# A change to a kernel

A Trainium2 kernel in Tile for eight cores. Each change is traced through the code before it is run; then its result is given, and at the end why.

## The inputs

From the reference program:

~~~python
D_MODEL = 1024
BATCH = 1
SEQ = 256
DEPTH = 1
SB_HEAD_DIM = 64
SB_WIDTH = D_MODEL
SB_HEADS = SB_WIDTH // SB_HEAD_DIM
QUERY_BLOCK = 128
ML_HEADS = 4
ML_WIDTH = D_MODEL
ML_HEAD_DIM = ML_WIDTH // ML_HEADS
ML_CHUNK = 64
CONV_WIDTH = 4
N_EXPERTS = 32
TOP_K = 4
D_FF = D_MODEL
SWIGLU_LIMIT = 7.0
SWIGLU_ALPHA = 1.702
MOE_BLOCK = 128
N_MOD = 6
EPS = 1e-6
IN_SPLIT = (SB_WIDTH, SB_WIDTH, SB_WIDTH, 2 * ML_WIDTH, ML_WIDTH, ML_WIDTH, ML_HEADS, ML_HEADS, D_MODEL, D_MODEL)
N_IN = 3 * SB_WIDTH + 4 * ML_WIDTH + 2 * ML_HEADS + 2 * D_MODEL
kernel_name = "hybrid_stickbreak_mlstm_moe_adaln"
_drawn_inputs = setup_float32
def setup_float32(seed: int = 0) -> dict:
    key = jax.random.key(0)
    ks = jax.random.split(key, 24)
    f32 = jnp.float32
    nrm = lambda k, shape, s: jax.random.normal(k, shape, f32) * s
    return {
        "x": nrm(ks[0], (BATCH, SEQ, D_MODEL), 1.0),
        "c": nrm(ks[1], (BATCH, D_MODEL), 1.0),
        "ada_w": nrm(ks[2], (DEPTH, D_MODEL, N_MOD * D_MODEL), 0.2 * D_MODEL ** -0.5),
        "ada_b": nrm(ks[3], (DEPTH, N_MOD * D_MODEL), 0.02),
        "norm1_g": 1.0 + nrm(ks[4], (DEPTH, D_MODEL), 0.02),
        "w_in": nrm(ks[5], (DEPTH, D_MODEL, N_IN), D_MODEL ** -0.5),
        "conv_w": nrm(ks[6], (DEPTH, CONV_WIDTH, 2 * ML_WIDTH), CONV_WIDTH ** -0.5),
        "conv_b": nrm(ks[7], (DEPTH, 2 * ML_WIDTH), 0.02),
        "ml_b_i": nrm(ks[8], (DEPTH, ML_HEADS), 0.1),
        "ml_b_f": jnp.broadcast_to(jnp.linspace(3.0, 6.0, ML_HEADS, dtype=f32), (DEPTH, ML_HEADS))
                   + nrm(ks[9], (DEPTH, ML_HEADS), 0.1),
        "ml_norm_g": 1.0 + nrm(ks[10], (DEPTH, ML_WIDTH), 0.02),
        "w_branch_a": nrm(ks[11], (DEPTH, SB_WIDTH, D_MODEL), SB_WIDTH ** -0.5),
        "w_branch_b": nrm(ks[12], (DEPTH, ML_WIDTH, D_MODEL), ML_WIDTH ** -0.5),
        "w_out": nrm(ks[13], (DEPTH, D_MODEL, D_MODEL), D_MODEL ** -0.5),
        "norm2_g": 1.0 + nrm(ks[14], (DEPTH, D_MODEL), 0.02),
        "router_w": nrm(ks[15], (DEPTH, D_MODEL, N_EXPERTS), D_MODEL ** -0.5),
        "router_b": nrm(ks[16], (DEPTH, N_EXPERTS), 0.01),
        "expert_w1": nrm(ks[17], (DEPTH, N_EXPERTS, D_MODEL, 2 * D_FF), D_MODEL ** -0.5),
        "expert_b1": nrm(ks[18], (DEPTH, N_EXPERTS, 2 * D_FF), 0.01),
        "expert_w2": nrm(ks[19], (DEPTH, N_EXPERTS, D_FF, D_MODEL), D_FF ** -0.5),
        "expert_b2": nrm(ks[20], (DEPTH, N_EXPERTS, D_MODEL), 0.01),
        "final_g": 1.0 + nrm(ks[21], (D_MODEL,), 0.02),
    }
def setup_float32(seed=0):
    import zlib
    import numpy as np
    out = dict(_drawn_inputs(seed))
    spreads = {}
    factors = {'ada_b': 3.565,
     'norm1_g': 8.0,
     'conv_w': 3.561,
     'conv_b': 200.0,
     'ml_b_i': 200.0,
     'ml_b_f': 3.798,
     'ml_norm_g': 8.0,
     'norm2_g': 8.0,
     'router_b': 8.0,
     'expert_b1': 31.096,
     'expert_b2': 64.0,
     'final_g': 20.906}
    for name, (base, spread) in spreads.items():
        noise = np.random.default_rng([zlib.crc32(name.encode()), seed]).standard_normal(out[name].shape)
        drawn = base * np.exp(spread * noise) if base else spread * noise
        out[name] = jnp.asarray(drawn.astype(out[name].dtype))
    for name, factor in factors.items():
        out[name] = (out[name] * factor).astype(out[name].dtype)
    return out
def setup_inputs():
    return {k: jnp.asarray(v).astype(jnp.bfloat16) for k, v in setup_float32(0).items()}
~~~

## The kernel

This version passes the check below. Parts that the changes do not touch are left out, as marked.

~~~python
from concourse import mybir
import concourse.bass as bass
BF = mybir.dt.bfloat16
F = mybir.dt.float32
ALU = mybir.AluOpType
ACTF = mybir.ActivationFunctionType
G8 = [list(range(8))]
EPS = 1e-6
CAP = 64
DEPTH = 4
NRING = 14
def input_shard_spec():
    ax = ("core_a", "core_b", "hbm")
    return {
        "ada_w": (None, None, ax),
        "expert_w1": (None, ax, None, None),
        "expert_w2": (None, ax, None, None),
        "expert_b1": (None, ax, None),
        "expert_b2": (None, ax, None),
        "w_out": (None, ("core_a", "core_b"), None),
        "ml_norm_g": (None, ("core_a", "core_b")),
    }
def kernel(tc, ins, outs):
    nc = tc.nc
    V, A, P, T, S = nc.vector, nc.scalar, nc.gpsimd, nc.tensor, nc.sync
    pida = nc.partition_id()
    pid = pida
    hd = pid // 2
    up = pid % 2
    hv, pidv = hd, pid
# ... lines 31 to 34 left out
    with sbp as sb, ringp as ring, wkp as wk, psp as ps:
        nps = [0]
        def bank(name, dt=F, n=512, parts=128):
            return ps.tile([parts, n], dt, name=name, tag="bank")
        def t(name, shape, dt=F, tag=None):
            return sb.tile(shape, dt, name=name, tag=tag or name)
        def slot(name, shape, dt=BF):
            return ring.tile(shape, dt, name=name, tag="ring")
        x2v = ins["x"][0]
        rows = t("rows", [86, 128], BF)
        c8 = t("c8", [8, 128], BF)
        xt = t("xt", [128, 2, 1024], BF, "s1")
        for b in range(2):
            A.dma_start(out=xt[:, b], in_=x2v[b * 128:(b + 1) * 128, :])
        S.dma_start(out=c8[:], in_=ins["c"][0, :].rearrange("(k p) -> k p", p=128))
        adaw = []
        for j in range(2):
            w = slot(f"adaw{j}", [128, 4, 768])
            S.dma_start(out=w[:], in_=ins["ada_w"][0, j * 512:(j + 1) * 512].rearrange("(k p) f -> p k f", p=128))
            adaw.append(w)
        A.dma_start(out=rows[0:48, :], in_=ins["ada_b"][0, :].rearrange("(k p) -> k p", p=128))
        A.dma_start(out=rows[48:56, :], in_=ins["norm1_g"][0, :].rearrange("(k p) -> k p", p=128))
        A.dma_start(out=rows[56:64, :], in_=ins["norm2_g"][0, :].rearrange("(k p) -> k p", p=128))
        A.dma_start(out=rows[84:86, :], in_=ins["ml_norm_g"][0, :].rearrange("(k p) -> k p", p=128))
        for j in range(2):
            A.dma_start(out=rows[64 + 8 * j:72 + 8 * j, :], in_=ins["conv_w"][0, :, bass.ds(hd * 256 + j * 1024, 256)].rearrange("t (c p) -> t c p", p=128))
        for j in range(2):
            A.dma_start(out=rows[80 + 2 * j:82 + 2 * j, :], in_=ins["conv_b"][0, bass.ds(hd * 256 + j * 1024, 256)].rearrange("(c p) -> c p", p=128))
        win = ins["w_in"][0].rearrange("(k p) f -> p k f", p=128)
        SYNC = mybir.DependencyInfo(mybir.DependencyClass.Sync, mybir.DependencyReason.DATA)
        dmas = []
        def big(dst, src):
            h = dst.shape[1] // 2
            for i in range(2):
                d = S.dma_start(out=dst[:, i * h:(i + 1) * h], in_=src[:, i * h:(i + 1) * h])
                if len(dmas) >= DEPTH:
                    tc.add_manual_dep(d.ins, dmas[-DEPTH].ins.name, SYNC, reason="throttle")
                dmas.append(d)
        WQ = slot("WQ", [128, 8, 512])
        WV = slot("WV", [128, 8, 512])
        WX = slot("WX", [128, 8, 512])
        WD = slot("WD", [128, 4096])
        yall = slot("yall", [128, 8, 2, 256])
        wq, wkk = WQ[:, :, 0:256], WQ[:, :, 256:512]
        wv, wg = WV[:, :, 0:256], WV[:, :, 256:512]
        wx, wo = WX[:, :, 0:256], WX[:, :, 256:512]
        wout, wo2 = WD[:, 0:2048].rearrange("p (c f) -> p c f", c=2), WD[:, 2048:4096].rearrange("p (c f) -> p c f", c=2)
        def wload(dst, off):
            big(dst, win[:, :, bass.ds(off, 256)])
        u3 = hd * 256 + up * 3072
        wload(wq, u3)
        wload(wkk, u3 + 1024)
        wif = t("wif", [128, 8, 8], BF)
        S.dma_start(out=wif[:], in_=win[:, :, 7168:7176])
        bif = t("bif", [33, 4], BF)
        S.dma_start(out=bif[0:1, :], in_=ins["ml_b_i"][0:1, :])
        S.dma_start(out=bif[32:33, :], in_=ins["ml_b_f"][0:1, :])
        wload(wv, u3 + 2048)
        wload(wg, hd * 256 + up * 1024 + 7176)
        big(wout, ins["w_out"][0].rearrange("(c p) f -> p c f", p=128))
        rw = t("rw", [128, 8, 32], BF)
        S.dma_start(out=rw[:], in_=ins["router_w"][0].rearrange("(k p) e -> p k e", p=128))
        rb = t("rb", [1, 32], BF)
        S.dma_start(out=rb[:], in_=ins["router_b"][0:1, :])
        xo = t("xo", [128, 256], BF)
        for q in range(4):
            S.dma_start(out=xo[q * 32:(q + 1) * 32, :], in_=x2v[bass.ds(pid * 32, 32), q * 256:(q + 1) * 256])
        fgr = t("fgr", [4, 256], BF)
        S.dma_start(out=fgr[:], in_=ins["final_g"][:].rearrange("(q f) -> q f", q=4))
        b1 = t("b1", [128, 2048], BF)
        w1c, w2c = {}, {}
        def load_expert(e):
            for c in range(4):
                w = ring.tile([128, 8, 2, 256], BF, name=f"w1_{e}_{c}", tag="ring")
                for g in range(2):
                    big(w[:, :, g, :], ins["expert_w1"][0, e].rearrange("(k p) (g c f) -> g c p k f", p=128, g=2, c=4)[g, c])
                w1c[e, c] = w
            for c in range(2):
                if e == 3:
                    w = ring.tile([128, 2, 8, 256], BF, name=f"w2_{e}_{c}", tag="ring")
                    for g in range(2):
                        big(w[:, g], ins["expert_w2"][0, e].rearrange("(k p) (q f) -> q p k f", p=128, q=4)[2 * c + g])
                    w2c[e, c] = w
                    continue
                w = ring.tile([128, 4, 1024], BF, name=f"w2_{e}_{c}", tag="ring")
                for g in range(2):
                    big(w[:, 2 * g:2 * g + 2, :], ins["expert_w2"][0, e].rearrange("(c k p) f -> c p k f", p=128, c=4)[2 * c + g])
                w2c[e, c] = w
        def memset(eng, name, shape, dt, val):
            z = t(name, shape, dt)
            eng.memset(z[:], val)
            return z
        def asel(out, in_, pattern, op, fill, base, cm):
            P.affine_select(out=out, in_=in_, pattern=pattern, compare_op=op, fill=fill, base=base, channel_multiplier=cm)
        onesb = memset(V, "onesb", [128, 128], BF, 1.0)
        onesf = memset(V, "onesf", [128, 256], F, 1.0)
        identb = t("identb", [128, 128], BF)
# ... lines 132 to 157 left out
        iot = t("iot", [128, CAP], F)
        P.iota(iot[:], pattern=[[1, CAP]], base=-1000, channel_multiplier=0, allow_small_or_imprecise_dtypes=True)
        nhalf = memset(V, "nhalf", [128, 2], F, -0.5)
        P.memset(b1[:], 0.0)
        S.dma_start(out=b1[0:4, :], in_=ins["expert_b1"][0])
        b2 = t("b2", [4, 1024], BF)
        S.dma_start(out=b2[:], in_=ins["expert_b2"][0])
        cps = bank("cps", BF, 1024)
        T.transpose(cps[:, 96:104], c8[:], identb[0:8, 0:8])
        cc = t("cc", [128, 8])
        V.tensor_copy(cc[:], cps[:, 96:104])
        cc = cc[:]
        thc = t("thc", [128, 8])
        A.activation(thc[:], cc, ACTF.Tanh, scale=0.5)
        sc = t("sc", [128, 8])
        V.tensor_scalar(sc[:], thc[:], 0.5, 0.5, op0=ALU.mult, op1=ALU.add)
        V.tensor_tensor(sc[:], sc[:], cc, op=ALU.mult)
        chl = t("chl", [128, 8, 2], BF)
        V.tensor_copy(chl[:, :, 0], sc[:])
        V.tensor_tensor(chl[:, :, 1], sc[:], chl[:, :, 0], op=ALU.subtract)
        cps2 = bank("cps2", BF, 1024)
        T.transpose(cps2[:, 0:86], rows[:], identb[0:86, 0:86])
        cols = t("cols", [128, 86])
        V.tensor_copy(cols[:], cps2[:, 0:86])
        mps = bank("mps")
        for j in range(6):
            for k in range(8):
# ... lines 185 to 189 left out
            (r,) = co.sems
            inc = co.remote_dma_broadcast_einops(modg[:], mymod[:], remote_sem=r, repeat="R p f -> S p R f")
            co.wait_inc(r, inc, acquire=[modg[:]])
        ssq = t("ssq", [128, 2])
        for b in range(2):
            sq = t(f"sq{b}", [128, 1024], BF, f"g{b}")
            if b:
                V.tensor_tensor_reduce(sq[:], xt[:, b, :], xt[:, b, :], 1.0, 0.0, ALU.mult, ALU.add, ssq[:, b:b + 1])
            else:
                A.activation(sq[:], xt[:, b, :], ACTF.Square, accum_out=ssq[:, b:b + 1])
        ms = t("ms", [128, 2])
# ... lines 201 to 205 left out
        for b in range(2):
            V.tensor_scalar(dgh[:, b], identf[:], rst[:, b:b + 1], None, op0=ALU.mult)
            V.scalar_tensor_tensor(dgl[:, b], identf[:], rst[:, b:b + 1], dgh[:, b], op0=ALU.mult, op1=ALU.subtract)
        wdiag = t("wdiag", [128, 20, 128], BF, "s6")
        for i in range(20):
            V.tensor_scalar(wdiag[:, i, :], identb[:], cols[:, 64 + i:65 + i], None, op0=ALU.mult)
        xnp = []
        for k2 in range(4):
            xp = bank(f"xp{k2}")
            n = 0
            for k in (2 * k2, 2 * k2 + 1):
                for b in range(2):
                    for dg in (dgh, dgl):
                        T.matmul(xp[:, (k % 2) * 256 + b * 128:(k % 2) * 256 + b * 128 + 128], xt[:, b, k * 128:(k + 1) * 128], dg[:, b], start=(n == 0), stop=(n == 7), skip_group_check=True)
                        n += 1
            xnp.append(xp)
        xn = [xnp[k // 2][:, (k % 2) * 256:(k % 2 + 1) * 256] for k in range(8)]
        mod = t("mod", [128, 48])
        V.tensor_tensor(mod[:], modg[:].rearrange("p r f -> p (r f)"), cols[:, 0:48], op=ALU.add)
        A1 = t("A1", [128, 8])
        V.scalar_tensor_tensor(A1[:], mod[:, 8:16], 1.0, cols[:, 48:56], op0=ALU.add, op1=ALU.mult)
        hh = t("hh", [128, 8, 256], BF, "s3")
        hl = t("hl", [128, 8, 256], BF, "s2")
        for k in range(8):
            if k % 2:
                V.tensor_scalar(hh[:, k, :], xn[k], A1[:, k:k + 1], mod[:, k:k + 1], op0=ALU.mult, op1=ALU.add)
            else:
                A.activation(hh[:, k, :], xn[k], ACTF.Identity, scale=A1[:, k:k + 1], bias=mod[:, k:k + 1])
        mrp = bank("mrp")
        T.transpose(mrp[0:8, 0:128], mod[:, 16:24], identf[:])
        T.transpose(mrp[0:8, 128:256], mod[:, 40:48], identf[:])
        mrow = t("mrow", [8, 256])
        V.tensor_scalar(mrow[:, 0:128], mrp[0:8, 0:128], 0.5, None, op0=ALU.mult)
        V.tensor_copy(mrow[:, 128:256], mrp[0:8, 128:256])
        def projT(dst, w, c, lo=False):
            n = 16 if lo else 8
            for i in range(n):
                k = i // 2 if lo else i
                hx = hl if (lo and i % 2) else hh
                T.matmul(dst, w[:, k, c * 128:(c + 1) * 128], hx[:, k, :], start=(i == 0), stop=(i == n - 1))
        def projV(dst):
            for b in range(2):
                for k in range(8):
                    T.matmul(dst[:, b * 256:(b + 1) * 256], hh[:, k, b * 128:(b + 1) * 128], wv[:, k, :], start=(k == 0), stop=(k == 7))
        yab = t("yab", [128, 2, 256], BF)
        vsb = t("vsb", [128, 2, 256], BF)
        def after(b_, a_):
            tc.add_manual_dep(b_.ins, a_.ins.name, mybir.DependencyInfo(mybir.DependencyClass.NoSync, mybir.DependencyReason.SCHED_ONLY), reason="order")
        thg = t("thg", [128, 512], F)
        gps_ = {}
        def early_prep():
            gp = bank("gp")
            gps_[0] = gp
            for c in range(2):
                projT(gp[:, c * 256:(c + 1) * 256], wg, c)
            for j in range(2):
                gb_ = bank("gb_")
                for k in range(4):
                    T.matmul(gb_[:, k * 128:(k + 1) * 128], selr[:, j * 4 + k, :], mrow[:, 0:128], start=True, stop=True)
                V.tensor_tensor(wo2[:, :, j * 512:(j + 1) * 512], wout[:, :, j * 512:(j + 1) * 512], gb_[:].unsqueeze(1).broadcast_to([128, 2, 512]), op=ALU.mult)
        def gate_tanh():
            A.activation(thg[:], gps_[0][:], ACTF.Tanh, scale=0.5)
        def attention():
# ... lines 269 to 274 left out
            for k in range(8):
                h3 = wk.tile([128, 256], F, name="h3")
# ... lines 277 to 286 left out
            for c in range(2):
# ... lines 288 to 295 left out
                k3s.append(k3)
            V.tensor_copy(vsb[:].rearrange("p b f -> p (b f)"), vps[:])
            yps = [bank(f"yp{c}") for c in range(2)]
            zt = {}
            for c in range(2):
                q3, k3 = q3s[c], k3s[c]
                z2 = [bank(f"z{c}{hx}") for hx in range(2)]
                for ko, lo_, hi_ in ((0, 0, 256), (128, 256, 384)):
                    for hx in range(2):
                        sl = slice(hx * 64, hx * 64 + 64)
                        T.matmul(z2[hx][:, lo_:hi_], k3[sl, ko:ko + 128], q3[sl, ko:256], start=(ko == 0), stop=False, skip_group_check=True)
                for hx in range(2):
                    z = z2[hx]
                    T.matmul(z[:, 0:128], identb[:], negm[:], start=False, stop=False, skip_group_check=True)
                    T.matmul(z[:, 256:384], identb[:], negm[:], start=False, stop=False, skip_group_check=True)
                    sph = t(f"sph{c}{hx}", [128, 384], BF, f"a{2 * c + hx}")
                    A.activation(sph[:], z[:, 0:384], ACTF.Softplus)
                    spz = t(f"spz{c}{hx}", [128, 384], F, f"g{2 * c + hx}")
                    last = A.activation(spz[:], z[:, 0:384], ACTF.Softplus)
                    spl = wk.tile([128, 384], BF, name="spl")
                    V.tensor_tensor(spl[:], spz[:], sph[:], op=ALU.subtract)
                    for sp_ in (sph, spl):
                        T.matmul(z[:, 0:256], ntri[:], sp_[:, 0:256], start=False, stop=False, skip_group_check=True)
                        T.matmul(z[:, 128:256], negone[:], sp_[:, 256:384], start=False, stop=False, skip_group_check=True)
                        T.matmul(z[:, 256:384], ntri[:], sp_[:, 256:384], start=False, stop=sp_ is spl, skip_group_check=True)
                    zs.append((c, hx, z, yps[c]))
            early_prep()
            pre2 = t("pre2", [1, 2])
            ex0 = A.activation(pre2[:], onesf[0:1, 0:2], ACTF.Exp)
            after(ex0, last)
            for c, hx, z, yp in zs:
                aT = t(f"aT{c}{hx}", [128, 384], BF, f"g{2 * c + hx}")
                after(A.activation(aT[:], z[:, 0:384], ACTF.Exp), ex0)
                sl = slice(hx * 64, hx * 64 + 64)
# ... lines 330 to 336 left out
        def mlstm():
            A.dma_start(out=wo, in_=win[:, :, bass.ds(hd * 256 + 6144, 256)])
            A.dma_start(out=wx, in_=ins["w_branch_b"][0, :, bass.ds(hd * 256, 256)].rearrange("(k p) f -> p k f", p=128))
            wsel = memset(V, "wsel", [128, 8, 33], BF, 0.0)
            V.tensor_copy(wsel[:, :, 0:1], wif[:, :, bass.ds(hv, 1)])
            V.tensor_copy(wsel[:, :, 32:33], wif[:, :, bass.ds(hv + 4, 1)])
            gps = bank("gps")
            for k in range(8):
                T.matmul(gps[0:33, 0:256], wsel[:, k, :], hh[:, k, :], start=(k == 0), stop=(k == 7))
            cps_ = []
            for n_, w in enumerate((wq, wkk)):
                cp = bank(f"cp{n_}")
                for c in range(2):
                    projT(cp[:, c * 256:(c + 1) * 256], w, c)
                cps_.append(cp)
            bff = t("bff", [33, 2])
            V.tensor_scalar(bff[32:33, 0:1], bif[32:33, bass.ds(hv, 1)], -1.0, None, op0=ALU.mult)
            V.tensor_copy(bff[0:1, 0:1], bif[0:1, bass.ds(hv, 1)])
            spf = t("spf", [1, 256])
            A.activation(spf[:], gps[32:33, 0:256], ACTF.Softplus, scale=-1.0, bias=bff[32:33, 0:1])
            nB = t("nB", [1, 256])
            V.tensor_tensor_scan(nB[:], onesf[0:1, :], spf[:], 0.0, op0=ALU.mult, op1=ALU.add)
# ... lines 359 to 383 left out
            for n_, (w, c0) in enumerate(((wq, 0), (wkk, 8))):
# ... lines 385 to 388 left out
                else:
                    A.copy(cs[:].rearrange("p c t -> p (c t)"), cp[:])
                dst = t(f"mqk{n_}", [128, 2, 256], BF, f"a{2 + n_}")
                cv = bank(f"cv{n_}")
                for c in range(2):
                    o = cv[:, c * 256:(c + 1) * 256]
                    T.matmul(o, wdiag[:, c0 + 6 + c, :], cs[:, c, :], start=(c == 0), stop=False, skip_group_check=True)
                    T.matmul(o, wdiag[:, 16 + 2 * n_ + c, :], onesb2[:], start=False, stop=False, skip_group_check=True)
                    for tap in (2, 1, 0):
                        d = 3 - tap
                        T.matmul(o[:, d:256], wdiag[:, c0 + 2 * tap + c, :], cs[:, c, 0:256 - d], start=False, stop=(tap == 0 and c == 1), skip_group_check=True)
                th = t(f"th{n_}", [128, 512], F, f"g{3 if n_ else 0}")
                A.activation(th[:], cv[:], ACTF.Tanh, scale=0.5)
                V.scalar_tensor_tensor(dst[:].rearrange("p c t -> p (c t)"), th[:], 1.0, cv[:], op0=ALU.add, op1=ALU.mult)
                qks.append(dst)
            mq, mk = qks
            vps = bank("vps2")
            projV(vps)
            A.copy(vsb[:].rearrange("p b f -> p (b f)"), vps[:])
            sps = bank("sps")
            for c in range(2):
                T.matmul(sps[:, 0:256], mk[:, c, 0:128], mq[:, c, :], start=(c == 0), stop=False, skip_group_check=True)
            for c in range(2):
                T.matmul(sps[:, 256:384], mk[:, c, 128:256], mq[:, c, 128:256], start=False, stop=(c == 1), skip_group_check=True)
            ST = t("ST", [128, 384], BF, "zb0")
# ... lines 414 to 422 left out
            nsq = t("nsq", [128, 512], BF, "zb1")
            A.activation(nsq[:], num[:], ACTF.Square)
            for b in range(2):
                for c in range(2):
                    T.matmul(dps[:, 2 + b:3 + b], nsq[:, c * 256 + b * 128:c * 256 + b * 128 + 128], onesq[:, 0:1], start=False, stop=(b == 1 and c == 1), skip_group_check=True)
            op_ = bank("op_")
            for c in range(2):
                projT(op_[:, c * 256:(c + 1) * 256], wo, c)
            tho = t("tho", [128, 512], F, "g0")
            A.activation(tho[:], op_[:], ACTF.Tanh, scale=0.5)
            dab = t("dab", [128, 2])
            A.activation(dab[:], dps[:, 0:2], ACTF.Abs)
            V.tensor_tensor(dab[:], dab[:], emt[:], op=ALU.max)
            dsq = t("dsq", [128, 2])
# ... lines 437 to 441 left out
            for b in range(2):
                dg = wk.tile([128, 128], F, name="dg")
                V.tensor_scalar(dg[:], identf[:], rh[:, b:b + 1], None, op0=ALU.mult)
                T.matmul(rhb[:, b * 128:(b + 1) * 128], onesf[:, 0:128], dg[:], start=True, stop=True)
            ngh = t("ngh", [128, 2])
            V.tensor_scalar(ngh[:], cols[:, 84:86], 0.5, None, op0=ALU.mult)
            rhs_ = t("rhs_", [128, 256], F, "d0")
            A.copy(rhs_[:], rhb[:, 0:256])
            V.scalar_tensor_tensor(tho[:], tho[:], 1.0, num[:], op0=ALU.add, op1=ALU.mult)
            for c in range(2):
                V.scalar_tensor_tensor(yab[:, c, :], tho[:, c * 256:(c + 1) * 256], ngh[:, c:c + 1], rhs_[:], op0=ALU.mult, op1=ALU.mult)
        onesq = memset(V, "onesq", [128, 128], BF, 1.0 / 256)
        onesb2 = memset(V, "onesb2", [128, 256], BF, 1.0)
        with tc.If(up < 1) as cmp:
            attention()
        with cmp.Else():
            mlstm()
            early_prep()
            gate_tanh()
        with tc.collective(replica_groups=G8, shared_outs=[yall[:]], sems=1) as co:
            (r,) = co.sems
            inc = co.remote_dma_broadcast_einops(yall[:], yab[:], remote_sem=r, repeat="R p c f -> S p R c f")
            co.wait_inc(r, inc, acquire=[yall[:]])
        ysel = t("ysel", [128, 4, 512], BF, "s2")
        yav = yall[:].rearrange("p (h u) c t -> p h u (c t)", u=2)
        for i in range(2):
            (A.copy if i else V.tensor_copy)(ysel[:, 2 * i:2 * i + 2, :], yav[:, 2 * i:2 * i + 2, bass.ds(up, 1), :].rearrange("p h u t -> p (h u) t"))
        mp = bank("mp")
        for c in range(2):
            for k in range(8):
                T.matmul(mp[:, c * 256:(c + 1) * 256], wx[:, k, c * 128:(c + 1) * 128], ysel[:, k // 2, (k % 2) * 256:(k % 2 + 1) * 256], start=(k == 0), stop=(k == 7))
        mT = t("mT", [128, 2, 2, 128], BF)
        for c in range(2):
# ... lines 475 to 488 left out
        def late_prep():
# ... lines 490 to 494 left out
            for j in range(2):
                gb2 = bank("gb2")
                for k in range(4):
                    T.matmul(gb2[:, k * 128:(k + 1) * 128], selr[:, j * 4 + k, :], mrow[:, 128:256], start=True, stop=True)
                A.copy(g2f[:, j * 512:(j + 1) * 512], gb2[:])
            V.tensor_tensor(b2[:], b2[:], g2f[0:4, :], op=ALU.mult)
            A2 = t("A2", [128, 8])
            V.scalar_tensor_tensor(A2[:], mod[:, 32:40], 1.0, cols[:, 56:64], op0=ALU.add, op1=ALU.mult)
            rwf = t("rwf", [128, 8, 32], F, "a1")
            rwh = t("rwh", [128, 8, 64], BF, "a2")
            rw3 = t("rw3", [128, 8, 32], F, "a0")
            V.tensor_copy(rw3[:], rw[:])
            V.tensor_tensor(rwf[:], rw3[:], A2[:].unsqueeze(2).broadcast_to([128, 8, 32]), op=ALU.mult)
            V.tensor_copy(rwh[:, :, 0:32], rwf[:])
# ... lines 509 to 523 left out
        gq, g2f, A2, rwh, rbb = late_prep()
# ... lines 525 to 528 left out
        V.tensor_tensor(x2[:], xr[:, 0:256], xo[:], op=ALU.add)
        def rms_scale(xx, name, toks=False):
            sqs = t(name + "q", [128, 256], F, "d1")
            s1 = t(name + "s", [128, 1])
# ... lines 533 to 600 left out
        for k in range(8):
# ... lines 602 to 604 left out
            if k % 2:
                A.activation(hg[:, k, :], g_[:, 0:4 * CAP], ACTF.Identity, scale=A2[:, k:k + 1], bias=mod[:, 24 + k:25 + k])
            else:
                V.tensor_scalar(hg[:, k, :], g_[:, 0:4 * CAP], A2[:, k:k + 1], mod[:, 24 + k:25 + k], op0=ALU.mult, op1=ALU.add)
        for e in range(4):
            load_expert(e)
        def prep_combine():
            Wh = t("Wh", [128, 2, 4])
            V.tensor_scalar(Wh[:], Wo[:], 0.5, None, op0=ALU.mult)
            SW = t("SW", [128, 2, 4, 2, CAP], BF, "g0")
            for b in range(2):
                for d in range(2):
                    V.tensor_tensor(SW[:, b, :, d, :], Sm[:, b], Wh[:, b].unsqueeze(2).broadcast_to([128, 4, CAP]), op=ALU.mult)
            SWT = t("SWT", [128, 2, 4, 128], BF, "g1")
            for b in range(2):
                sp2 = bank("sp2", BF, 1024)
                for e in range(4):
                    T.transpose(sp2[:, e * 128:(e + 1) * 128], SW[:, b, e].rearrange("p d n -> p (d n)"), identb[:])
                V.tensor_copy(SWT[:, b].rearrange("p e t -> p (e t)"), sp2[:, 0:512])
            wtp = bank("wtp")
            for b in range(2):
                T.transpose(wtp[0:4, b * 128:(b + 1) * 128], Wo[:, b, :], identf[:])
            WT4 = t("WT4", [4, 2, 128], BF)
            V.tensor_copy(WT4[:].rearrange("p b t -> p (b t)"), wtp[0:4, 0:256])
            acc = [[bank(f"acc{b}{j}") for j in range(2)] for b in range(2)]
            for b in range(2):
                for j in range(2):
                    T.matmul(acc[b][j][:], WT4[:, b, :], b2[:, j * 512:(j + 1) * 512], start=True, stop=False, skip_group_check=True)
            return SWT, acc
        for e in range(4):
            act = wk.tile([128, 8, CAP], BF, name="act")
            xe = hg[:, :, e * CAP:(e + 1) * CAP]
            for c in range(4):
# ... lines 638 to 646 left out
                gt = wk.tile([128, n], F, name="gt")
                V.tensor_scalar(gt[:], gl[:, 0:n], 7.0, None, op0=ALU.min)
                tg = wk.tile([128, n], F, name="tg")
                A.activation(tg[:], gt[:], ACTF.Tanh, scale=0.851)
                lt = wk.tile([128, n], F, name="lt")
# ... lines 652 to 662 left out
            ys = wk.tile([128, 512], BF, name="ys")
# ... lines 664 to 670 left out
        with tc.collective(replica_groups=G8, shared_outs=[ra2[:]], sems=4) as co:
            incs = []
            for q in range(4):
# ... lines 674 to 678 left out
                yz = wk.tile([128, 256], BF, name="yz")
# ... lines 680 to 713 left out
~~~

## The check

Each version is built for the chip and then run in the instruction-level simulator with its race detector on. The run must end, and the outputs must be finite and agree with the reference within bounds. A version can fail by a data race, a semaphore race, a deadlock, NaN or inf, wrong values, a read of memory that it has not written, or a refusal by the build. The simulator fills memory that was never written with NaN and refuses most reads of bytes that still belong to an earlier tile. Tile gives a tile its slot at its first write; tiles of one tag take their slots in the order in which the code first writes them, while other ready work may be reordered; a deadlock over slots is found when the kernel is built.

## Change 1, to the kernel above

~~~diff
--- before.py
+++ after.py
@@ -41,25 +41,22 @@
         def slot(name, shape, dt=BF):
             return ring.tile(shape, dt, name=name, tag="ring")
         x2v = ins["x"][0]
-        rows = t("rows", [86, 128], BF)
+        rows = t("rows", [56, 128], BF)
+        rows2 = t("rows2", [10, 128], BF)
+        cwb = t("cwb", [10, 256], BF)
         c8 = t("c8", [8, 128], BF)
         xt = t("xt", [128, 2, 1024], BF, "s1")
-        for b in range(2):
-            A.dma_start(out=xt[:, b], in_=x2v[b * 128:(b + 1) * 128, :])
+        A.dma_start(out=xt[:], in_=x2v.rearrange("(b p) d -> p b d", p=128))
         S.dma_start(out=c8[:], in_=ins["c"][0, :].rearrange("(k p) -> k p", p=128))
         adaw = []
         for j in range(2):
             w = slot(f"adaw{j}", [128, 4, 768])
             S.dma_start(out=w[:], in_=ins["ada_w"][0, j * 512:(j + 1) * 512].rearrange("(k p) f -> p k f", p=128))
             adaw.append(w)
-        A.dma_start(out=rows[0:48, :], in_=ins["ada_b"][0, :].rearrange("(k p) -> k p", p=128))
-        A.dma_start(out=rows[48:56, :], in_=ins["norm1_g"][0, :].rearrange("(k p) -> k p", p=128))
-        A.dma_start(out=rows[56:64, :], in_=ins["norm2_g"][0, :].rearrange("(k p) -> k p", p=128))
-        A.dma_start(out=rows[84:86, :], in_=ins["ml_norm_g"][0, :].rearrange("(k p) -> k p", p=128))
+        S.dma_start(out=rows[0:48, :], in_=ins["ada_b"][0, :].rearrange("(k p) -> k p", p=128))
+        S.dma_start(out=rows[48:56, :], in_=ins["norm1_g"][0, :].rearrange("(k p) -> k p", p=128))
         for j in range(2):
-            A.dma_start(out=rows[64 + 8 * j:72 + 8 * j, :], in_=ins["conv_w"][0, :, bass.ds(hd * 256 + j * 1024, 256)].rearrange("t (c p) -> t c p", p=128))
-        for j in range(2):
-            A.dma_start(out=rows[80 + 2 * j:82 + 2 * j, :], in_=ins["conv_b"][0, bass.ds(hd * 256 + j * 1024, 256)].rearrange("(c p) -> c p", p=128))
+            S.dma_start(out=cwb[4 * j:4 * j + 4, :], in_=ins["conv_w"][0, :, bass.ds(hd * 256 + j * 1024, 256)])
         win = ins["w_in"][0].rearrange("(k p) f -> p k f", p=128)
         SYNC = mybir.DependencyInfo(mybir.DependencyClass.Sync, mybir.DependencyReason.DATA)
         dmas = []
@@ -84,42 +81,12 @@
         u3 = hd * 256 + up * 3072
         wload(wq, u3)
         wload(wkk, u3 + 1024)
+        S.dma_start(out=cwb[8:10, :], in_=ins["conv_b"][0].rearrange("(j f) -> j f", j=2)[:, bass.ds(hd * 256, 256)])
         wif = t("wif", [128, 8, 8], BF)
         S.dma_start(out=wif[:], in_=win[:, :, 7168:7176])
-        bif = t("bif", [33, 4], BF)
-        S.dma_start(out=bif[0:1, :], in_=ins["ml_b_i"][0:1, :])
-        S.dma_start(out=bif[32:33, :], in_=ins["ml_b_f"][0:1, :])
         wload(wv, u3 + 2048)
         wload(wg, hd * 256 + up * 1024 + 7176)
         big(wout, ins["w_out"][0].rearrange("(c p) f -> p c f", p=128))
-        rw = t("rw", [128, 8, 32], BF)
-        S.dma_start(out=rw[:], in_=ins["router_w"][0].rearrange("(k p) e -> p k e", p=128))
-        rb = t("rb", [1, 32], BF)
-        S.dma_start(out=rb[:], in_=ins["router_b"][0:1, :])
-        xo = t("xo", [128, 256], BF)
-        for q in range(4):
-            S.dma_start(out=xo[q * 32:(q + 1) * 32, :], in_=x2v[bass.ds(pid * 32, 32), q * 256:(q + 1) * 256])
-        fgr = t("fgr", [4, 256], BF)
-        S.dma_start(out=fgr[:], in_=ins["final_g"][:].rearrange("(q f) -> q f", q=4))
-        b1 = t("b1", [128, 2048], BF)
-        w1c, w2c = {}, {}
-        def load_expert(e):
-            for c in range(4):
-                w = ring.tile([128, 8, 2, 256], BF, name=f"w1_{e}_{c}", tag="ring")
-                for g in range(2):
-                    big(w[:, :, g, :], ins["expert_w1"][0, e].rearrange("(k p) (g c f) -> g c p k f", p=128, g=2, c=4)[g, c])
-                w1c[e, c] = w
-            for c in range(2):
-                if e == 3:
-                    w = ring.tile([128, 2, 8, 256], BF, name=f"w2_{e}_{c}", tag="ring")
-                    for g in range(2):
-                        big(w[:, g], ins["expert_w2"][0, e].rearrange("(k p) (q f) -> q p k f", p=128, q=4)[2 * c + g])
-                    w2c[e, c] = w
-                    continue
-                w = ring.tile([128, 4, 1024], BF, name=f"w2_{e}_{c}", tag="ring")
-                for g in range(2):
-                    big(w[:, 2 * g:2 * g + 2, :], ins["expert_w2"][0, e].rearrange("(c k p) f -> c p k f", p=128, c=4)[2 * c + g])
-                w2c[e, c] = w
         def memset(eng, name, shape, dt, val):
             z = t(name, shape, dt)
             eng.memset(z[:], val)
@@ -158,16 +125,58 @@
         iot = t("iot", [128, CAP], F)
         P.iota(iot[:], pattern=[[1, CAP]], base=-1000, channel_multiplier=0, allow_small_or_imprecise_dtypes=True)
         nhalf = memset(V, "nhalf", [128, 2], F, -0.5)
+        w1c, w2c = {}, {}
+        def load_expert(e, small=()):
+            small = list(small)
+            for c in range(4):
+                w = ring.tile([128, 8, 2, 256], BF, name=f"w1_{e}_{c}", tag="ring")
+                for g in range(2):
+                    big(w[:, :, g, :], ins["expert_w1"][0, e].rearrange("(k p) (g c f) -> g c p k f", p=128, g=2, c=4)[g, c])
+                w1c[e, c] = w
+                if small:
+                    small.pop(0)()
+            for c in range(2):
+                if e == 3:
+                    w = ring.tile([128, 2, 8, 256], BF, name=f"w2_{e}_{c}", tag="ring")
+                    for g in range(2):
+                        big(w[:, g], ins["expert_w2"][0, e].rearrange("(k p) (q f) -> q p k f", p=128, q=4)[2 * c + g])
+                    w2c[e, c] = w
+                    continue
+                w = ring.tile([128, 4, 1024], BF, name=f"w2_{e}_{c}", tag="ring")
+                for g in range(2):
+                    big(w[:, 2 * g:2 * g + 2, :], ins["expert_w2"][0, e].rearrange("(c k p) f -> c p k f", p=128, c=4)[2 * c + g])
+                w2c[e, c] = w
+        rw = t("rw", [128, 8, 32], BF)
+        rb = t("rb", [1, 32], BF)
+        xo = t("xo", [128, 256], BF)
+        fgr = t("fgr", [4, 256], BF)
+        bif = t("bif", [33, 4], BF)
+        b1 = t("b1", [128, 2048], BF)
+        b2 = t("b2", [4, 1024], BF)
+        def small0():
+            S.dma_start(out=rw[:], in_=ins["router_w"][0].rearrange("(k p) e -> p k e", p=128))
+            S.dma_start(out=rb[:], in_=ins["router_b"][0:1, :])
+        def small1():
+            for q in range(4):
+                S.dma_start(out=xo[q * 32:(q + 1) * 32, :], in_=x2v[bass.ds(pid * 32, 32), q * 256:(q + 1) * 256])
+        def small2():
+            S.dma_start(out=fgr[:], in_=ins["final_g"][:].rearrange("(q f) -> q f", q=4))
+            S.dma_start(out=b1[0:4, :], in_=ins["expert_b1"][0])
+            S.dma_start(out=b2[:], in_=ins["expert_b2"][0])
+        S.dma_start(out=rows2[0:8, :], in_=ins["norm2_g"][0, :].rearrange("(k p) -> k p", p=128))
+        S.dma_start(out=rows2[8:10, :], in_=ins["ml_norm_g"][0, :].rearrange("(k p) -> k p", p=128))
+        S.dma_start(out=bif[0:1, :], in_=ins["ml_b_i"][0:1, :])
+        S.dma_start(out=bif[32:33, :], in_=ins["ml_b_f"][0:1, :])
         P.memset(b1[:], 0.0)
-        S.dma_start(out=b1[0:4, :], in_=ins["expert_b1"][0])
-        b2 = t("b2", [4, 1024], BF)
-        S.dma_start(out=b2[:], in_=ins["expert_b2"][0])
+        load_expert(0, (small0, small1, small2))
         cps = bank("cps", BF, 1024)
         T.transpose(cps[:, 96:104], c8[:], identb[0:8, 0:8])
         cc = t("cc", [128, 8])
         V.tensor_copy(cc[:], cps[:, 96:104])
         cc = cc[:]
         thc = t("thc", [128, 8])
+        pre0 = t("pre0", [1, 2])
+        A.activation(pre0[:], onesf[0:1, 0:2], ACTF.Tanh)
         A.activation(thc[:], cc, ACTF.Tanh, scale=0.5)
         sc = t("sc", [128, 8])
         V.tensor_scalar(sc[:], thc[:], 0.5, 0.5, op0=ALU.mult, op1=ALU.add)
@@ -175,10 +184,6 @@
         chl = t("chl", [128, 8, 2], BF)
         V.tensor_copy(chl[:, :, 0], sc[:])
         V.tensor_tensor(chl[:, :, 1], sc[:], chl[:, :, 0], op=ALU.subtract)
-        cps2 = bank("cps2", BF, 1024)
-        T.transpose(cps2[:, 0:86], rows[:], identb[0:86, 0:86])
-        cols = t("cols", [128, 86])
-        V.tensor_copy(cols[:], cps2[:, 0:86])
         mps = bank("mps")
         for j in range(6):
             for k in range(8):
@@ -190,6 +195,17 @@
             (r,) = co.sems
             inc = co.remote_dma_broadcast_einops(modg[:], mymod[:], remote_sem=r, repeat="R p f -> S p R f")
             co.wait_inc(r, inc, acquire=[modg[:]])
+        cps2 = bank("cps2", BF, 1024)
+        T.transpose(cps2[:, 0:56], rows[:], identb[0:56, 0:56])
+        for c in range(2):
+            T.transpose(cps2[:, 64 + 16 * c:74 + 16 * c], cwb[:, c * 128:(c + 1) * 128], identb[0:10, 0:10])
+        T.transpose(cps2[:, 96:106], rows2[:], identb[0:10, 0:10])
+        cols = t("cols", [128, 56])
+        V.tensor_copy(cols[:], cps2[:, 0:56])
+        ccol = t("ccol", [128, 32])
+        V.tensor_copy(ccol[:, 0:26], cps2[:, 64:90])
+        col2 = t("col2", [128, 10])
+        V.tensor_copy(col2[:], cps2[:, 96:106])
         ssq = t("ssq", [128, 2])
         for b in range(2):
             sq = t(f"sq{b}", [128, 1024], BF, f"g{b}")
@@ -206,9 +222,6 @@
         for b in range(2):
             V.tensor_scalar(dgh[:, b], identf[:], rst[:, b:b + 1], None, op0=ALU.mult)
             V.scalar_tensor_tensor(dgl[:, b], identf[:], rst[:, b:b + 1], dgh[:, b], op0=ALU.mult, op1=ALU.subtract)
-        wdiag = t("wdiag", [128, 20, 128], BF, "s6")
-        for i in range(20):
-            V.tensor_scalar(wdiag[:, i, :], identb[:], cols[:, 64 + i:65 + i], None, op0=ALU.mult)
         xnp = []
         for k2 in range(4):
             xp = bank(f"xp{k2}")
@@ -220,6 +233,13 @@
                         n += 1
             xnp.append(xp)
         xn = [xnp[k // 2][:, (k % 2) * 256:(k % 2 + 1) * 256] for k in range(8)]
+        wdiag = t("wdiag", [128, 2, 10, 128], BF, "s6")
+        for c in range(2):
+            for i in range(10):
+                V.tensor_scalar(wdiag[:, c, i, :], identb[:], ccol[:, 16 * c + i:16 * c + i + 1], None, op0=ALU.mult)
+        wsel = memset(P, "wsel", [128, 8, 33], BF, 0.0)
+        V.tensor_copy(wsel[:, :, 0:1], wif[:, :, bass.ds(hv, 1)])
+        V.tensor_copy(wsel[:, :, 32:33], wif[:, :, bass.ds(hv + 4, 1)])
         mod = t("mod", [128, 48])
         V.tensor_tensor(mod[:], modg[:].rearrange("p r f -> p (r f)"), cols[:, 0:48], op=ALU.add)
         A1 = t("A1", [128, 8])
@@ -227,7 +247,7 @@
         hh = t("hh", [128, 8, 256], BF, "s3")
         hl = t("hl", [128, 8, 256], BF, "s2")
         for k in range(8):
-            if k % 2:
+            if k % 4 == 3:
                 V.tensor_scalar(hh[:, k, :], xn[k], A1[:, k:k + 1], mod[:, k:k + 1], op0=ALU.mult, op1=ALU.add)
             else:
                 A.activation(hh[:, k, :], xn[k], ACTF.Identity, scale=A1[:, k:k + 1], bias=mod[:, k:k + 1])
@@ -253,11 +273,13 @@
             tc.add_manual_dep(b_.ins, a_.ins.name, mybir.DependencyInfo(mybir.DependencyClass.NoSync, mybir.DependencyReason.SCHED_ONLY), reason="order")
         thg = t("thg", [128, 512], F)
         gps_ = {}
-        def early_prep():
-            gp = bank("gp")
-            gps_[0] = gp
-            for c in range(2):
-                projT(gp[:, c * 256:(c + 1) * 256], wg, c)
+        def early_prep(part):
+            if part == 0:
+                gp = bank("gp")
+                gps_[0] = gp
+                for c in range(2):
+                    projT(gp[:, c * 256:(c + 1) * 256], wg, c)
+                return
             for j in range(2):
                 gb_ = bank("gb_")
                 for k in range(4):
@@ -296,7 +318,7 @@
                 k3s.append(k3)
             V.tensor_copy(vsb[:].rearrange("p b f -> p (b f)"), vps[:])
             yps = [bank(f"yp{c}") for c in range(2)]
-            zt = {}
+            z4 = {}
             for c in range(2):
                 q3, k3 = q3s[c], k3s[c]
                 z2 = [bank(f"z{c}{hx}") for hx in range(2)]
@@ -308,6 +330,12 @@
                     z = z2[hx]
                     T.matmul(z[:, 0:128], identb[:], negm[:], start=False, stop=False, skip_group_check=True)
                     T.matmul(z[:, 256:384], identb[:], negm[:], start=False, stop=False, skip_group_check=True)
+                    z4[c, hx] = z
+            for c in range(2):
+                if c:
+                    early_prep(0)
+                for hx in range(2):
+                    z = z4[c, hx]
                     sph = t(f"sph{c}{hx}", [128, 384], BF, f"a{2 * c + hx}")
                     A.activation(sph[:], z[:, 0:384], ACTF.Softplus)
                     spz = t(f"spz{c}{hx}", [128, 384], F, f"g{2 * c + hx}")
@@ -319,7 +347,6 @@
                         T.matmul(z[:, 128:256], negone[:], sp_[:, 256:384], start=False, stop=False, skip_group_check=True)
                         T.matmul(z[:, 256:384], ntri[:], sp_[:, 256:384], start=False, stop=sp_ is spl, skip_group_check=True)
                     zs.append((c, hx, z, yps[c]))
-            early_prep()
             pre2 = t("pre2", [1, 2])
             ex0 = A.activation(pre2[:], onesf[0:1, 0:2], ACTF.Exp)
             after(ex0, last)
@@ -337,9 +364,6 @@
         def mlstm():
             A.dma_start(out=wo, in_=win[:, :, bass.ds(hd * 256 + 6144, 256)])
             A.dma_start(out=wx, in_=ins["w_branch_b"][0, :, bass.ds(hd * 256, 256)].rearrange("(k p) f -> p k f", p=128))
-            wsel = memset(V, "wsel", [128, 8, 33], BF, 0.0)
-            V.tensor_copy(wsel[:, :, 0:1], wif[:, :, bass.ds(hv, 1)])
-            V.tensor_copy(wsel[:, :, 32:33], wif[:, :, bass.ds(hv + 4, 1)])
             gps = bank("gps")
             for k in range(8):
                 T.matmul(gps[0:33, 0:256], wsel[:, k, :], hh[:, k, :], start=(k == 0), stop=(k == 7))
@@ -349,6 +373,9 @@
                 for c in range(2):
                     projT(cp[:, c * 256:(c + 1) * 256], w, c)
                 cps_.append(cp)
+            vps = bank("vps2")
+            projV(vps)
+            A.copy(vsb[:].rearrange("p b f -> p (b f)"), vps[:])
             bff = t("bff", [33, 2])
             V.tensor_scalar(bff[32:33, 0:1], bif[32:33, bass.ds(hv, 1)], -1.0, None, op0=ALU.mult)
             V.tensor_copy(bff[0:1, 0:1], bif[0:1, bass.ds(hv, 1)])
@@ -392,19 +419,23 @@
                 cv = bank(f"cv{n_}")
                 for c in range(2):
                     o = cv[:, c * 256:(c + 1) * 256]
-                    T.matmul(o, wdiag[:, c0 + 6 + c, :], cs[:, c, :], start=(c == 0), stop=False, skip_group_check=True)
-                    T.matmul(o, wdiag[:, 16 + 2 * n_ + c, :], onesb2[:], start=False, stop=False, skip_group_check=True)
+                    T.matmul(o, wdiag[:, c, 4 * n_ + 3, :], cs[:, c, :], start=(c == 0), stop=False, skip_group_check=True)
+                    T.matmul(o, wdiag[:, c, 8 + n_, :], onesb2[:], start=False, stop=False, skip_group_check=True)
                     for tap in (2, 1, 0):
                         d = 3 - tap
-                        T.matmul(o[:, d:256], wdiag[:, c0 + 2 * tap + c, :], cs[:, c, 0:256 - d], start=False, stop=(tap == 0 and c == 1), skip_group_check=True)
+                        T.matmul(o[:, d:256], wdiag[:, c, 4 * n_ + tap, :], cs[:, c, 0:256 - d], start=False, stop=(tap == 0 and c == 1), skip_group_check=True)
                 th = t(f"th{n_}", [128, 512], F, f"g{3 if n_ else 0}")
                 A.activation(th[:], cv[:], ACTF.Tanh, scale=0.5)
                 V.scalar_tensor_tensor(dst[:].rearrange("p c t -> p (c t)"), th[:], 1.0, cv[:], op0=ALU.add, op1=ALU.mult)
                 qks.append(dst)
             mq, mk = qks
-            vps = bank("vps2")
-            projV(vps)
-            A.copy(vsb[:].rearrange("p b f -> p (b f)"), vps[:])
+            op_ = bank("op_")
+            for c in range(2):
+                projT(op_[:, c * 256:(c + 1) * 256], wo, c)
+            tho = t("tho", [128, 512], F, "g0")
+            A.activation(tho[:], op_[:], ACTF.Tanh, scale=0.5)
+            early_prep(0)
+            gate_tanh()
             sps = bank("sps")
             for c in range(2):
                 T.matmul(sps[:, 0:256], mk[:, c, 0:128], mq[:, c, :], start=(c == 0), stop=False, skip_group_check=True)
@@ -425,11 +456,6 @@
             for b in range(2):
                 for c in range(2):
                     T.matmul(dps[:, 2 + b:3 + b], nsq[:, c * 256 + b * 128:c * 256 + b * 128 + 128], onesq[:, 0:1], start=False, stop=(b == 1 and c == 1), skip_group_check=True)
-            op_ = bank("op_")
-            for c in range(2):
-                projT(op_[:, c * 256:(c + 1) * 256], wo, c)
-            tho = t("tho", [128, 512], F, "g0")
-            A.activation(tho[:], op_[:], ACTF.Tanh, scale=0.5)
             dab = t("dab", [128, 2])
             A.activation(dab[:], dps[:, 0:2], ACTF.Abs)
             V.tensor_tensor(dab[:], dab[:], emt[:], op=ALU.max)
@@ -444,7 +470,7 @@
                 V.tensor_scalar(dg[:], identf[:], rh[:, b:b + 1], None, op0=ALU.mult)
                 T.matmul(rhb[:, b * 128:(b + 1) * 128], onesf[:, 0:128], dg[:], start=True, stop=True)
             ngh = t("ngh", [128, 2])
-            V.tensor_scalar(ngh[:], cols[:, 84:86], 0.5, None, op0=ALU.mult)
+            V.tensor_scalar(ngh[:], col2[:, 8:10], 0.5, None, op0=ALU.mult)
             rhs_ = t("rhs_", [128, 256], F, "d0")
             A.copy(rhs_[:], rhb[:, 0:256])
             V.scalar_tensor_tensor(tho[:], tho[:], 1.0, num[:], op0=ALU.add, op1=ALU.mult)
@@ -456,16 +482,21 @@
             attention()
         with cmp.Else():
             mlstm()
-            early_prep()
-            gate_tanh()
+        onesw = memset(P, "onesw", [128, 512], BF, 0.0)
+        def warm(n):
+            wb = bank("wb")
+            for i in range(n):
+                T.matmul(wb[:], identb[:], onesw[:], start=True, stop=True)
         with tc.collective(replica_groups=G8, shared_outs=[yall[:]], sems=1) as co:
             (r,) = co.sems
             inc = co.remote_dma_broadcast_einops(yall[:], yab[:], remote_sem=r, repeat="R p c f -> S p R c f")
             co.wait_inc(r, inc, acquire=[yall[:]])
+        early_prep(1)
+        warm(6)
         ysel = t("ysel", [128, 4, 512], BF, "s2")
         yav = yall[:].rearrange("p (h u) c t -> p h u (c t)", u=2)
         for i in range(2):
-            (A.copy if i else V.tensor_copy)(ysel[:, 2 * i:2 * i + 2, :], yav[:, 2 * i:2 * i + 2, bass.ds(up, 1), :].rearrange("p h u t -> p (h u) t"))
+            V.tensor_copy(ysel[:, 2 * i:2 * i + 2, :], yav[:, 2 * i:2 * i + 2, bass.ds(up, 1), :].rearrange("p h u t -> p (h u) t"))
         mp = bank("mp")
         for c in range(2):
             for k in range(8):
@@ -499,7 +530,7 @@
                 A.copy(g2f[:, j * 512:(j + 1) * 512], gb2[:])
             V.tensor_tensor(b2[:], b2[:], g2f[0:4, :], op=ALU.mult)
             A2 = t("A2", [128, 8])
-            V.scalar_tensor_tensor(A2[:], mod[:, 32:40], 1.0, cols[:, 56:64], op0=ALU.add, op1=ALU.mult)
+            V.scalar_tensor_tensor(A2[:], mod[:, 32:40], 1.0, col2[:, 0:8], op0=ALU.add, op1=ALU.mult)
             rwf = t("rwf", [128, 8, 32], F, "a1")
             rwh = t("rwh", [128, 8, 64], BF, "a2")
             rw3 = t("rw3", [128, 8, 32], F, "a0")
@@ -606,7 +637,7 @@
                 A.activation(hg[:, k, :], g_[:, 0:4 * CAP], ACTF.Identity, scale=A2[:, k:k + 1], bias=mod[:, 24 + k:25 + k])
             else:
                 V.tensor_scalar(hg[:, k, :], g_[:, 0:4 * CAP], A2[:, k:k + 1], mod[:, 24 + k:25 + k], op0=ALU.mult, op1=ALU.add)
-        for e in range(4):
+        for e in range(1, 4):
             load_expert(e)
         def prep_combine():
             Wh = t("Wh", [128, 2, 4])
~~~

### Trace

1. Hunks in order.
- Head: `rows` shrinks to 56 rows; new `rows2` [10,128] and `cwb` [10,256]; `xt` is loaded by one DMA; the row loads move to the `S` queue.
- Weight loads: `conv_b` goes to `cwb[8:10]`; `bif`, `rw`, `rb`, `xo`, `fgr`, `b1` and `load_expert` move down.
- Setup: small loads become closures; `load_expert(0, ...)` runs early on tag "ring"; `pre0` is added.
- Columns: `cps2` moves after the first collective and is written in four transposes, then read into `cols`, `ccol` and `col2`.
- `wdiag` becomes [128,2,10,128]; `wsel` moves out of `mlstm` and its memset goes to `P`.
- `hh` splits 6 to 2 between `A` and `V`.
- `early_prep` splits into two parts; the attention `z` loop splits; `projV`, `op_`, `tho` and the gate move earlier in `mlstm`.
- `onesw`, `warm(6)`; `ysel` copies both on `V`; the late expert loop starts at 1; `A2` and `ngh` read `col2`.

2. Does the single `xt` load put the same data in place? `x2v.rearrange("(b p) d -> p b d", p=128)` gives [128,2,1024]: row b*128+p goes to partition p, block b. The two old DMAs did the same. Partitions lead on the SBUF side, so the mapping holds.

3. Are all rows of `rows`, `rows2` and `cwb` written? `rows`: 0:48 and 48:56, so 56 of 56. `rows2`: 0:8 `norm2_g`, 8:10 `ml_norm_g` (sharded to 256 values, two rows of 128), so 10 of 10. `cwb`: j=0 writes 0:4, j=1 writes 4:8, and `conv_b` writes 8:10 from a [2,1024] view cut to 256 columns. All ten rows are full, so the transposes' inputs are written.

4. Do the convolution columns keep their meaning? Row i of `cwb` is 4*j+tap for the taps and 8+j for the biases. For c=0 the transpose goes to `cps2[:, 64:74]`, for c=1 to `cps2[:, 80:90]`. `ccol` column 16*c+i equals `cps2` column 64+16*c+i. `wdiag[:, c, 4 * n_ + tap, :]` for n_=1, tap=2, c=1 is i=6, `ccol` 22, `cps2` 86: row 6 of `cwb`, second half, tap 2 of k. The bias uses 8+n_. The used values are right.

5. Which `cps2` columns are read, and are they all written? Writers on the bf16 bank:
- `cps2[:, 0:56]` from `rows`;
- c=0: `cps2[:, 64:74]`; c=1: `cps2[:, 80:90]`;
- `cps2[:, 96:106]` from `rows2`.

Readers:
- `cols` reads 0:56: covered.
- `col2` reads 96:106: covered.
- `V.tensor_copy(ccol[:, 0:26], cps2[:, 64:90])` reads 64 through 89, 26 columns. Columns 74 to 79 lie between the two transposes.

Could a transpose spill into 74:80? The Trainium skill's PSUM page says that a two-byte transpose writes 4-byte words, pairing two slots, and pads only a last slot without a partner. Ten is even and 64 is even, so the last pair is 72 and 73, and nothing reaches 74. Could another line write the tile? `cps2` is named only in these printed, contiguous lines, with no memset. `first_mm` clears bits, not data, and does not fill bytes either.

So on all 128 partitions six bf16 columns are read with no writer under this tile. The old code read 0:86 from one transpose of 86 columns, without a gap. The bank holds either never-written bytes or what an earlier "bank" tile left there.

6. Does it matter that the six values are unused? `wdiag` takes `ccol` 0..9 and 16..25, so 10..15 never reach arithmetic, and the outputs would not carry them. The copy itself is still an instruction that reads those bytes, on every core and every schedule, outside the `If`. The check counts the read, not its use.

7. Does the early `load_expert(0)` overfill the ring at build? Printed ring tiles outside the experts: `adaw0`, `adaw1`, WQ, WV, WX, WD, `yall`, seven. Expert 0 adds 4+2, giving 13, against `NRING = 14` (the pool line itself is left out). Expert 0 is written before WX and `yall`, so those two take slots 12 and 13 without any release. Experts 1 to 3, 18 tiles, come after `hg`: the first can take the spare slot, and the next can take slots such as `adaw0`, whose readers have long been issued. No cycle appears.

8. Does the order of `b1` survive? `P.memset(b1[:], 0.0)` stands before `load_expert(0, (small0, small1, small2))`, and the `b1[0:4]` DMA is in `small2`, popped after chunk c=2. The overlap makes Tile order the DMA after the memset. Three closures, four chunks: `rw`, `rb`, `xo`, `fgr`, `b1` and `b2` are all loaded.

9. Attention banks: `yp0`, `yp1` and four `z` can take at most six; `early_prep(0)` adds `gp`, at most seven. Part 1 runs after the collective, so its `gb_` no longer competes here. `negm` is added to every `z` before the softplus of that `z`. The left-out tail of `attention` is not judged.

10. `mlstm`: `tho` takes tag "g0" after `th0`, whose last reader is the `scalar_tensor_tensor` into `dst`, already issued. `vsb` is written once before use. Whether left-out lines take "g0" between cannot be seen. `wsel` is zeroed on `P` in SBUF, then overwritten on `V`; Tile orders the overlap.

11. `warm`: `onesw` is bf16 SBUF, zeroed on `P`, which may not touch PSUM but does not here. `wb` is [128,512] fp32, one bank, and nobody reads it. `early_prep(1)` writes `wo2` from `wout`, `selr` and `mrow`, all set before the branch. `ngh` reads `col2[:, 8:10]` and `A2` reads `col2[:, 0:8]`, matching the rows of step 3.

12. Weighing. SBUF growth is about 2 to 3 KiB and its total cannot be formed from the printed lines. No build refusal or slot cycle was found. The certain fault is the copy of step 5: it meets columns 74 to 79 of `cps2` unwritten, early, on every schedule. NaN on the way would be the other face of the same read. The forecast is a stop at the `ccol` copy for reading memory that was not written.

Verdict before the run: it reads memory that it has not written, or goes out of bounds (chance of passing: 7 in 100).

### Result

The version read memory that it had not written, or went out of bounds.

~~~text
concourse.bass_interp.WorkerFailure: Worker process crashed during simulation: 2 (exit code 1), 3 (exit code 1), 5 (exit code 1), 6 (exit code 1), 8 (exit code 1)
Worker 2 raised RuntimeError: Attempt to read data for psum tensor cps2_307 (id: 3) accessed memory that's partially uninitialized
(The other workers' errors are in this exception's `raised`, and on stderr.)
~~~

## Trying a fix

Step 5 of the trace found this fault. The message names the PSUM tensor `cps2_307` as partially uninitialized, which is the tile that `V.tensor_copy(ccol[:, 0:26], cps2[:, 64:90])` reads across columns 74 to 79. The two ten-column `cwb` transposes leave exactly those six unwritten.

~~~diff
--- before.py
+++ after.py
@@ -204,5 +204,6 @@
         V.tensor_copy(cols[:], cps2[:, 0:56])
         ccol = t("ccol", [128, 32])
-        V.tensor_copy(ccol[:, 0:26], cps2[:, 64:90])
+        for c in range(2):
+            V.tensor_copy(ccol[:, 16 * c:16 * c + 10], cps2[:, 64 + 16 * c:74 + 16 * c])
         col2 = t("col2", [128, 10])
         V.tensor_copy(col2[:], cps2[:, 96:106])
~~~

Each copy now reads only the ten columns that its transpose wrote, 64:74 and 80:90, and fills `ccol` 0:10 and 16:26, exactly what `wdiag` reads. The `cols` and `col2` reads were covered already. No space is added, only one copy. The remaining risk is a fault that the early stop hid: a slot order in the moved `mlstm` or attention lines, the early ring loads, or a race near a collective. Chance of passing: 77 in 100.

The patched version passed the check.

The run confirms that the gap was the only obstacle to the check, though the patched version was not run on a chip. The patch cures the fault: no copy reads a column of `cps2` that lacks a writer. It gives up one merged copy and no part of the change. The risks that the forecast listed did not appear in this run.

## Why change 1 failed

The deciding rule is the check's own: a `V.tensor_copy` whose read covers unwritten bytes is refused, whatever later code does with the values. Before the change one transpose of 86 columns wrote all of 0:86, the range that its one copy read, so there was no gap. On a chip the six stale values would land in `ccol` 10 to 15, which `wdiag` never takes. The Vector lanes work element by element, so the results would not change (chip not run).

The trace in hindsight. Step 5 decided it, and step 6 rightly saw that the values go unused while the read still counts. Step 5's pairing of ten even columns agrees with the Trainium skill's PSUM page. Step 7's count holds: the printed ring tiles written before WX and `yall` are `adaw0`, `adaw1`, WQ, WV, WD and six of expert 0, eleven, so WX and `yall` are the twelfth and thirteenth. The first result already settles that the build finishes, which closes step 7's deadlock doubt. Step 12 put the growth in SBUF slightly too high: the printed tiles add 1,848 bytes in each partition before padding, about 1.8 KiB. Steps 7, 9, 10 and 12 left unseen lines open; the patched version, which differs from the failing one only in this copy, clears them for the check.

To carry over. When the writes into a tile change, as when one transpose is split into several with gaps between them, compare each reader's range with the union of the ranges written before it, even for elements that later code ignores.
